# Extra TensorE matmuls at the end of the routing phase

A Trainium2 kernel in raw Bass, reviewed for correctness before it was run.

## The reference

~~~python
import jax, jax.numpy as jnp
from jax import lax
import numpy as np
D_MODEL = 1024
BATCH = 1
SEQ = 128
DEPTH = 2
DEC_BATCH = 1
DEC_SEQ = 512
PAST_LEN = 256
GRID_W = 64
MLA_HEADS = D_MODEL // 128
MLA_NOPE = 64
MLA_ROPE = 32
MLA_V = 64
MLA_Q_RANK = 384
MLA_KV_RANK = 256
ROPE_BASE = 10000.0
Q_BLOCK = 128
HG_HEADS = D_MODEL // 256
HG_DK = 64
HG_DV = 64
HG_CHUNK = 16
HG_Z_CLIP = 60.0
MASK_NEG = -1e30
RW_HEADS = D_MODEL // 256
RW_HD = 64
RW_W_RANK = 64
RW_A_RANK = 64
RW_G_RANK = 128
RW_GN_EPS = 64e-5
N_EXPERTS = 16
EXPERT_FF = 1024
EC_FACTOR = 2
MLA_WIDTH = MLA_HEADS * MLA_V
HG_KW = HG_HEADS * HG_DK
HG_WIDTH = HG_HEADS * HG_DV
RW_WIDTH = RW_HEADS * RW_HD
MIX_WIDTH = MLA_WIDTH + HG_WIDTH + RW_WIDTH
MLA_COLS = MLA_Q_RANK + MLA_KV_RANK + MLA_ROPE
HG_COLS = 3 * HG_KW + 2 * HG_WIDTH
RW_COLS = 3 * RW_WIDTH + 2 * RW_W_RANK + 2 * RW_A_RANK + RW_G_RANK
IN_COLS = MLA_COLS + HG_COLS + RW_COLS
DEEPNORM_ALPHA = (2 * DEPTH) ** 0.25
DEEPNORM_BETA = (8 * DEPTH) ** -0.25
LN_EPS = 1e-5
RMS_EPS = 1e-6
kernel_name = 'hybrid_mla_hgrn2_rwkv7_ec_diffusion_step'
def _split(a, sizes):
    return jnp.split(a, [int(i) for i in np.cumsum(sizes)[:-1]], axis=-1)
def _rmsnorm(x, g):
    xf = x.astype(jnp.float32)
    return (xf * lax.rsqrt(jnp.mean(xf * xf, -1, keepdims=True) + RMS_EPS) * g.astype(jnp.float32)).astype(x.dtype)
def _layernorm(x, g, b):
    xf = x.astype(jnp.float32)
    mu = jnp.mean(xf, -1, keepdims=True)
    var = jnp.mean(jnp.square(xf - mu), -1, keepdims=True)
    return ((xf - mu) * lax.rsqrt(var + LN_EPS) * g + b).astype(x.dtype)
def _modulation(cvec, ada_w, ada_b):
    m = jax.nn.silu(cvec) @ ada_w + ada_b
    return jnp.split(m[:, None, :], 6, axis=-1)
def _axial_rope(x):
    n_tok = x.shape[1]
    rows = n_tok // GRID_W
    quarter = MLA_ROPE // 4
    row = jnp.repeat(jnp.arange(rows), GRID_W)
    col = jnp.tile(jnp.arange(GRID_W), rows)
    pos = jnp.stack([row, col], axis=-1).astype(jnp.float32)
    inv_freq = ROPE_BASE ** (-jnp.arange(quarter, dtype=jnp.float32) / quarter)
    ang = (pos[:, :, None] * inv_freq).reshape((n_tok,) + (1,) * (x.ndim - 3) + (2, quarter))
    cos, sin = jnp.cos(ang), jnp.sin(ang)
    xa = x.astype(jnp.float32).reshape(x.shape[:-1] + (2, 2, quarter))
    x1, x2 = xa[..., 0, :], xa[..., 1, :]
    out = jnp.stack([x1 * cos - x2 * sin, x1 * sin + x2 * cos], axis=-2)
    return out.reshape(x.shape).astype(x.dtype)
def _mla_attend(q_nope, q_rope, k_nope, k_rope, v):
    bsz, n_q, n_h, _ = q_nope.shape
    nb = n_q // Q_BLOCK
    scale = (MLA_NOPE + MLA_ROPE) ** -0.5
    def blocks(a):
        return jnp.moveaxis(a.reshape((bsz, nb, Q_BLOCK) + a.shape[2:]), 1, 0)
    def attend_block(qb):
        qn, qr = qb
        s = jnp.einsum('bqhd,bkhd->bhqk', qn, k_nope) + jnp.einsum('bqhr,bkr->bhqk', qr, k_rope)
        pr = jax.nn.softmax(s.astype(jnp.float32) * scale, axis=-1).astype(v.dtype)
        return jnp.einsum('bhqk,bkhd->bqhd', pr, v)
    o = lax.map(attend_block, (blocks(q_nope), blocks(q_rope)))
    return jnp.moveaxis(o, 0, 1).reshape(bsz, n_q, n_h * MLA_V)
def _hgrn_chunk_scan(q, k, v, logf, s0):
    bsz, n_tok, n_h, _ = q.shape
    dv = v.shape[-1]
    nc = n_tok // HG_CHUNK
    def to_chunks(a):
        return a.reshape(bsz, nc, HG_CHUNK, n_h, a.shape[-1]).transpose(0, 3, 1, 2, 4)
    qc, kc, vc, gc = (to_chunks(a) for a in (q, k, v, logf))
    b = jnp.cumsum(gc, axis=3)
    b_last = b[:, :, :, -1:, :]
    causal = jnp.tril(jnp.ones((HG_CHUNK, HG_CHUNK), dtype=bool))[:, :, None]
    rel = jnp.where(causal, b[:, :, :, :, None, :] - b[:, :, :, None, :, :], MASK_NEG)
    att = jnp.einsum('bhntd,bhnsd,bhntsd->bhnts', qc, kc, jnp.exp(rel))
    o_intra = jnp.einsum('bhnts,bhnsv->bhntv', att, vc)
    kv_chunk = jnp.einsum('bhnsd,bhnsv->nbhdv', kc * jnp.exp(b_last - b), vc)
    decay_chunk = jnp.exp(b_last[:, :, :, 0, :]).transpose(2, 0, 1, 3)
    def step(s, inp):
        dec, kv = inp
        return dec[..., None] * s + kv, s
    s_final, s_start = lax.scan(step, s0, (decay_chunk, kv_chunk))
    o_inter = jnp.einsum('bhntd,nbhdv->bhntv', qc * jnp.exp(b), s_start)
    o = (o_intra + o_inter).transpose(0, 2, 3, 1, 4).reshape(bsz, n_tok, n_h, dv)
    return o, s_final
def _hgrn_mixer(cols, lb, norm_g, s0):
    f32 = jnp.float32
    bsz, n_tok, _ = cols.shape
    q, i, zf_fwd, zf_bwd, g = _split(cols.astype(f32), (HG_KW, HG_WIDTH, HG_KW, HG_KW, HG_WIDTH))
    def heads(a, d):
        return a.reshape(bsz, n_tok, HG_HEADS, d)
    qh = heads(jax.nn.silu(q), HG_DK)
    vh = heads(i, HG_DV)
    o_sum = jnp.zeros_like(vh)
    finals = []
    for d, zf in enumerate((zf_fwd, zf_bwd)):
        lb_d = lb[d].reshape(HG_HEADS, HG_DK)
        z = jnp.clip(heads(zf, HG_DK), -HG_Z_CLIP, HG_Z_CLIP)
        logf = jax.nn.log_sigmoid(z) + jnp.log1p(lb_d * jnp.exp(-z))
        kh = -jnp.expm1(logf)
        seq = (qh, kh, vh, logf)
        if d == 1:
            seq = tuple(t[:, ::-1] for t in seq)
        o, s_fin = _hgrn_chunk_scan(*seq, s0[:, d].astype(f32))
        if d == 1:
            o = o[:, ::-1]
        o_sum = o_sum + o
        finals.append(s_fin)
    o_n = o_sum * lax.rsqrt(jnp.mean(o_sum * o_sum, -1, keepdims=True) + RMS_EPS) * norm_g.astype(f32).reshape(HG_HEADS, HG_DV)
    out = (o_n * jax.nn.silu(heads(g, HG_DV))).reshape(bsz, n_tok, HG_WIDTH)
    return out.astype(cols.dtype), jnp.stack(finals, axis=1)
def _token_shift(a, mu):
    prev = jnp.pad(a[:, :-1], ((0, 0), (1, 0), (0, 0)))
    nxt = jnp.pad(a[:, 1:], ((0, 0), (0, 1), (0, 0)))
    return a + mu[0] * (prev - a) + mu[1] * (nxt - a)
def _rwkv_scan(r, w, k, v, kk, a, s0):
    def step(s, inp):
        r_t, w_t, k_t, v_t, kk_t, a_t = inp
        s_kk = jnp.einsum('bhvk,bhk->bhv', s, kk_t)
        s = s * w_t[:, :, None, :] - s_kk[..., None] * (kk_t * a_t)[:, :, None, :] + v_t[..., None] * k_t[:, :, None, :]
        return s, jnp.einsum('bhvk,bhk->bhv', s, r_t)
    xs = tuple(jnp.moveaxis(t, 1, 0) for t in (r, w, k, v, kk, a))
    s_final, y = lax.scan(step, s0, xs)
    return jnp.moveaxis(y, 0, 1), s_final
def _rwkv_mixer(cols, mu, w0, w2, a0, a2, g2, k_k, k_a, r_k, gn_w, gn_b, s0):
    f32 = jnp.float32
    bsz, n_tok, _ = cols.shape
    feat = _token_shift(cols.astype(f32), mu.astype(f32))
    r, k, v, wd_f, wd_b, ad_f, ad_b, gd = _split(feat, (RW_WIDTH,) * 3 + (RW_W_RANK,) * 2 + (RW_A_RANK,) * 2 + (RW_G_RANK,))
    def heads(a):
        return a.reshape(bsz, n_tok, RW_HEADS, RW_HD)
    gate = jax.nn.sigmoid(gd) @ g2.astype(f32)
    kk = heads(k * k_k.astype(f32))
    kk = kk * lax.rsqrt(jnp.maximum(jnp.sum(kk * kk, -1, keepdims=True), 1e-12))
    rh, vh = heads(r), heads(v)
    rk = r_k.astype(f32).reshape(RW_HEADS, RW_HD)
    y_sum = jnp.zeros_like(vh)
    bonus = jnp.zeros_like(vh)
    finals = []
    for d, (wd, ad) in enumerate(((wd_f, ad_f), (wd_b, ad_b))):
        w_log = -jnp.exp(-jax.nn.softplus(-(w0[d] + jnp.tanh(wd) @ w2[d])) - 0.5)
        aa = jax.nn.sigmoid(a0[d] + ad @ a2[d])
        kd = heads(k * (1.0 + (aa - 1.0) * k_a))
        seq = (rh, heads(jnp.exp(w_log)), kd, vh, kk, heads(aa))
        if d == 1:
            seq = tuple(t[:, ::-1] for t in seq)
        y, s_fin = _rwkv_scan(*seq, s0[:, d].astype(f32))
        if d == 1:
            y = y[:, ::-1]
        y_sum = y_sum + y
        finals.append(s_fin)
        bonus = bonus + jnp.sum(rh * kd * rk, -1, keepdims=True) * vh
    mu_y = jnp.mean(y_sum, -1, keepdims=True)
    var_y = jnp.mean(jnp.square(y_sum - mu_y), -1, keepdims=True)
    y_n = (y_sum - mu_y) * lax.rsqrt(var_y + RW_GN_EPS) * gn_w.reshape(RW_HEADS, RW_HD) + gn_b.reshape(RW_HEADS, RW_HD)
    out = (y_n + bonus).reshape(bsz, n_tok, RW_WIDTH) * gate
    return out.astype(cols.dtype), jnp.stack(finals, axis=1)
def _expert_choice(h, router, w1, w3, w2):
    bsz, n_tok, dm = h.shape
    xf = h.reshape(bsz * n_tok, dm)
    cap = EC_FACTOR * (bsz * n_tok) // N_EXPERTS
    aff = jax.nn.softmax((xf @ router).astype(jnp.float32), axis=-1)
    gate, idx = lax.top_k(aff.T, cap)
    xe = xf[idx]
    he = jax.nn.silu(jnp.einsum('ecd,edf->ecf', xe, w1)) * jnp.einsum('ecd,edf->ecf', xe, w3)
    ye = jnp.einsum('ecf,efd->ecd', he, w2) * gate[..., None].astype(h.dtype)
    y = jnp.zeros_like(xf).at[idx.reshape(-1)].add(ye.reshape(-1, dm))
    return y.reshape(bsz, n_tok, dm)
def _trunk_layer(x, mod, p, ctx):
    sh1, sc1, g1, sh2, sc2, g2 = mod
    bsz, n_tok, _ = x.shape
    h = x * (1 + sc1) + sh1
    cols = h @ p['w_in']
    mla_cols, hg_cols, rw_cols = _split(cols, (MLA_COLS, HG_COLS, RW_COLS))
    q_c, ckv, krope = _split(mla_cols, (MLA_Q_RANK, MLA_KV_RANK, MLA_ROPE))
    ckv = _rmsnorm(ckv, p['mla_kv_norm'])
    q = (_rmsnorm(q_c, p['mla_q_norm']) @ p['mla_w_uq']).reshape(bsz, n_tok, MLA_HEADS, MLA_NOPE + MLA_ROPE)
    q_nope, q_rope = q[..., :MLA_NOPE], q[..., MLA_NOPE:]
    if ctx is None:
        k_ckv, k_rope = ckv, krope
        hg_s0 = jnp.zeros((bsz, 2, HG_HEADS, HG_DK, HG_DV), jnp.float32)
        rw_s0 = jnp.zeros((bsz, 2, RW_HEADS, RW_HD, RW_HD), jnp.float32)
    else:
        ckv_c, krope_c, hg_s0, rw_s0 = ctx
        q_rope = _axial_rope(q_rope)
        k_ckv = jnp.concatenate([ckv_c.astype(ckv.dtype), ckv], axis=1)
        k_rope = jnp.concatenate([krope_c.astype(krope.dtype), _axial_rope(krope)], axis=1)
    kv = (k_ckv @ p['mla_w_ukv']).reshape(bsz, -1, MLA_HEADS, MLA_NOPE + MLA_V)
    mla_o = _mla_attend(q_nope, q_rope, kv[..., :MLA_NOPE], k_rope, kv[..., MLA_NOPE:])
    hg_o, hg_s = _hgrn_mixer(hg_cols, p['hg_lb'], p['hg_norm'], hg_s0)
    rw_o, rw_s = _rwkv_mixer(rw_cols, p['rw_mu'], p['rw_w0'], p['rw_w2'], p['rw_a0'], p['rw_a2'], p['rw_g2'],
                             p['rw_k_k'], p['rw_k_a'], p['rw_r_k'], p['rw_gn_w'], p['rw_gn_b'], rw_s0)
    mix = jnp.concatenate([mla_o, hg_o, rw_o], axis=-1) @ p['w_out']
    x = _layernorm(DEEPNORM_ALPHA * x + g1 * mix, p['ln_g'][0], p['ln_b'][0])
    h2 = x * (1 + sc2) + sh2
    ffn = _expert_choice(h2, p['router'], p['ex_w1'], p['ex_w3'], p['ex_w2'])
    x = _layernorm(DEEPNORM_ALPHA * x + g2 * ffn, p['ln_g'][1], p['ln_b'][1])
    return x, (ckv, krope, hg_s, rw_s)
def setup_inputs(seed: int = 0) -> dict:
    key = jax.random.key(seed)
    ks = iter(jax.random.split(key, 40))
    f32 = jnp.float32
    D = D_MODEL
    def nrm(shape, scale):
        return scale * jax.random.normal(next(ks), shape, f32)
    def unif(shape, lo, hi):
        return jax.random.uniform(next(ks), shape, f32, lo, hi)
    return {
        'x_prompt': nrm((BATCH, SEQ, D), 1.0),
        'x_sample': nrm((DEC_BATCH, DEC_SEQ, D), 1.0),
        'cache_ckv': nrm((DEC_BATCH, DEPTH, PAST_LEN, MLA_KV_RANK), 1.0),
        'cache_krope': nrm((DEC_BATCH, DEPTH, PAST_LEN, MLA_ROPE), 1.0),
        'state_hgrn': nrm((DEC_BATCH, DEPTH, 2, HG_HEADS, HG_DK, HG_DV), 0.5),
        'state_rwkv': nrm((DEC_BATCH, DEPTH, 2, RW_HEADS, RW_HD, RW_HD), 0.5),
        'c': nrm((DEC_BATCH, D), 1.0),
        'c_ctx': nrm((D,), 1.0),
        'ada_w': nrm((DEPTH, D, 6 * D), D ** -0.5),
        'ada_b': nrm((DEPTH, 6 * D), 0.02),
        'w_in': nrm((DEPTH, D, IN_COLS), D ** -0.5),
        'mla_q_norm': 1.0 + nrm((DEPTH, MLA_Q_RANK), 0.02),
        'mla_w_uq': nrm((DEPTH, MLA_Q_RANK, MLA_HEADS * (MLA_NOPE + MLA_ROPE)), MLA_Q_RANK ** -0.5),
        'mla_kv_norm': 1.0 + nrm((DEPTH, MLA_KV_RANK), 0.02),
        'mla_w_ukv': nrm((DEPTH, MLA_KV_RANK, MLA_HEADS * (MLA_NOPE + MLA_V)), MLA_KV_RANK ** -0.5),
        'hg_lb_logits': nrm((DEPTH, 2, HG_KW), 0.1),
        'hg_norm': 1.0 + nrm((DEPTH, HG_WIDTH), 0.02),
        'rw_mu': unif((DEPTH, 2, RW_COLS), 0.0, 0.5),
        'rw_w0': unif((DEPTH, 2, RW_WIDTH), -5.0, -0.5),
        'rw_w2': nrm((DEPTH, 2, RW_W_RANK, RW_WIDTH), 0.1 * RW_W_RANK ** -0.5),
        'rw_a0': nrm((DEPTH, 2, RW_WIDTH), 0.1),
        'rw_a2': nrm((DEPTH, 2, RW_A_RANK, RW_WIDTH), RW_A_RANK ** -0.5),
        'rw_g2': nrm((DEPTH, RW_G_RANK, RW_WIDTH), RW_G_RANK ** -0.5),
        'rw_k_k': 0.85 + nrm((DEPTH, RW_WIDTH), 0.02),
        'rw_k_a': 1.0 + nrm((DEPTH, RW_WIDTH), 0.02),
        'rw_r_k': nrm((DEPTH, RW_WIDTH), 0.1),
        'rw_gn_w': 1.0 + nrm((DEPTH, RW_WIDTH), 0.02),
        'rw_gn_b': nrm((DEPTH, RW_WIDTH), 0.01),
        'w_out': nrm((DEPTH, MIX_WIDTH, D), MIX_WIDTH ** -0.5 * DEEPNORM_BETA),
        'ln_g': 1.0 + nrm((DEPTH, 2, D), 0.02),
        'ln_b': nrm((DEPTH, 2, D), 0.02),
        'router': nrm((DEPTH, D, N_EXPERTS), D ** -0.5),
        'ex_w1': nrm((DEPTH, N_EXPERTS, D, EXPERT_FF), D ** -0.5),
        'ex_w3': nrm((DEPTH, N_EXPERTS, D, EXPERT_FF), D ** -0.5),
        'ex_w2': nrm((DEPTH, N_EXPERTS, EXPERT_FF, D), EXPERT_FF ** -0.5 * DEEPNORM_BETA),
    }
def reference(x_prompt, x_sample, cache_ckv, cache_krope, state_hgrn, state_rwkv, c, c_ctx,
              ada_w, ada_b, w_in, mla_q_norm, mla_w_uq, mla_kv_norm, mla_w_ukv,
              hg_lb_logits, hg_norm, rw_mu, rw_w0, rw_w2, rw_a0, rw_a2, rw_g2,
              rw_k_k, rw_k_a, rw_r_k, rw_gn_w, rw_gn_b, w_out, ln_g, ln_b,
              router, ex_w1, ex_w3, ex_w2):
    lb_w = jax.nn.softmax(hg_lb_logits.astype(jnp.float32), axis=0)
    hg_lb = jnp.maximum(jnp.cumsum(lb_w, axis=0) - lb_w[:1], 0.0)
    y_p, y_s = x_prompt, x_sample
    ckv_l, kr_l, hg_l, rw_l = [], [], [], []
    for l in range(DEPTH):
        p = {
            'w_in': w_in[l], 'mla_q_norm': mla_q_norm[l], 'mla_w_uq': mla_w_uq[l],
            'mla_kv_norm': mla_kv_norm[l], 'mla_w_ukv': mla_w_ukv[l],
            'hg_lb': hg_lb[l], 'hg_norm': hg_norm[l],
            'rw_mu': rw_mu[l], 'rw_w0': rw_w0[l], 'rw_w2': rw_w2[l], 'rw_a0': rw_a0[l], 'rw_a2': rw_a2[l],
            'rw_g2': rw_g2[l], 'rw_k_k': rw_k_k[l], 'rw_k_a': rw_k_a[l], 'rw_r_k': rw_r_k[l],
            'rw_gn_w': rw_gn_w[l], 'rw_gn_b': rw_gn_b[l],
            'w_out': w_out[l], 'ln_g': ln_g[l], 'ln_b': ln_b[l],
            'router': router[l], 'ex_w1': ex_w1[l], 'ex_w3': ex_w3[l], 'ex_w2': ex_w2[l],
        }
        y_p, (ckv, kr, hg_s, rw_s) = _trunk_layer(y_p, _modulation(c_ctx[None, :], ada_w[l], ada_b[l]), p, None)
        ckv_l.append(ckv)
        kr_l.append(kr)
        hg_l.append(hg_s.astype(x_prompt.dtype))
        rw_l.append(rw_s.astype(x_prompt.dtype))
        ctx = (cache_ckv[:, l], cache_krope[:, l], state_hgrn[:, l], state_rwkv[:, l])
        y_s, _ = _trunk_layer(y_s, _modulation(c, ada_w[l], ada_b[l]), p, ctx)
    return (y_p, y_s, jnp.stack(ckv_l, axis=1), jnp.stack(kr_l, axis=1), jnp.stack(hg_l, axis=1), jnp.stack(rw_l, axis=1))
_drawn_inputs = setup_inputs
def setup_inputs(seed=0):
    import zlib
    import numpy as np
    out = dict(_drawn_inputs(seed))
    spreads = {}
    factors = {'cache_ckv': 6.522,
     'cache_krope': 8.0,
     'state_hgrn': 8.0,
     'state_rwkv': 8.0,
     'mla_q_norm': 8.0,
     'mla_kv_norm': 2.864,
     'hg_norm': 8.0,
     'rw_w2': 3.071,
     'rw_gn_w': 8.0,
     'rw_gn_b': 38.991}
    for name, (base, spread) in spreads.items():
        noise = np.random.default_rng([zlib.crc32(name.encode()), seed]).standard_normal(out[name].shape)
        drawn = base * np.exp(spread * noise) if base else spread * noise
        out[name] = __import__('jax').numpy.asarray(drawn.astype(out[name].dtype))
    for name, factor in factors.items():
        out[name] = (out[name] * factor).astype(out[name].dtype)
    return out
~~~

## The kernel before

This version passed the check below.

Parts that the change does not touch are left out, as marked.

~~~python
from contextlib import ExitStack
import numpy as np
import concourse.bass as bass
from concourse import mybir
F32 = mybir.dt.float32
U32 = mybir.dt.uint32
ALU = mybir.AluOpType
ACT = mybir.ActivationFunctionType
AX = mybir.AxisListType.X
P = 128
DEPTH, DM, NPR, NSM = 2, 1024, 128, 512
NTOK = NPR + NSM
TILES = NTOK // P
KD = DM // P
PAST = 256
GRID_W = 64
NH, NOPE, ROPE, DV = 8, 64, 32, 64
QK = NOPE + ROPE
QR, KVR = 384, 256
MLA_COLS = QR + KVR + ROPE
HH, HD = 4, 64
HG0 = MLA_COLS
RW0 = HG0 + 5 * HH * HD
NRW = 9
NE, FF = 16, 1024
CAPS, CAPP = 2 * NSM // NE, 2 * NPR // NE
CAP = CAPS + CAPP
ORDER = ((0, CAPS, 1), (CAPS, CAP, 0))
C = 64
NCH = NTOK // C
ARENA = 43264
LV = 7
LVR = 8
ALPHA = float((2 * DEPTH) ** 0.25)
SCALE = float(QK) ** -0.5
PAD = NTOK + 3
TOKC = MLA_COLS + HH * HD
HGT = 6
WRING = 6
def pad_at(n):
    return n + 1 + (n >= NPR)
def constants():
# ... lines 43 to 91 left out
    return {
        "ident": np.eye(P, dtype=np.float32), "rwl": rwl.reshape(P, -1), "hgf": hgf, "rwm": rwm.reshape(P, -1),
        "blk": blk, "rope": rope.reshape(P, -1), "rot": rot, "turned": turned, "reset": reset.reshape(P, -1), "iota": iota,
        "base": base,
    }
PC = {}
# ... lines 98 to 102 left out
NPC = _n
# ... lines 104 to 140 left out
OUTS = [("y_p", (1, NPR, DM)), ("y_s", (1, NSM, DM)), ("n_ckv", (1, DEPTH, NPR, KVR)), ("n_kr", (1, DEPTH, NPR, ROPE)),
# ... lines 142 to 156 left out
def program(nc, d, o, depth=DEPTH):
    ctx = ExitStack()
    used = []
    with ctx:
        def sb(name, shape, dt=F32):
            return ctx.enter_context(nc.sbuf_tensor(name, shape, dt))
        def sem(name):
            s = ctx.enter_context(nc.semaphore(name))
            used.append(s)
            return s
        x = sb("x_sb", [P, TILES, DM])
        ident = sb("ident_sb", [P, P])
        rwl = sb("rwl_sb", [P, 2, LVR * C])
        rwm = sb("rwm_sb", [P, 2, P])
# ... lines 171 to 183 left out
        ps = ctx.enter_context(nc.psum_tensor("ps", [P, 8, 512], F32))
        mod_d = nc.dram_tensor("mod_d", (6, 2, KD, P), F32, kind="Internal").ap()
        h2_d = nc.dram_tensor("h2_d", (NTOK, DM), F32, kind="Internal").ap()
        ctx_d = nc.dram_tensor("ctx_d", (2, NE * CAPP), F32, kind="Internal").ap()
        def part(at, *shape, rows=P, dt=F32):
# ... lines 189 to 195 left out
            return v, at + n
        hT, a0 = part(0, KD, NTOK)
        mixT = hT
        hgT, a1 = part(a0, HGT, NTOK)
        rwT, a2 = part(a1, NRW, PAD)
# ... lines 201 to 209 left out
        S = {n: sem(n) for n in ("ld_cond", "st_y")}
        S.update({n: ctx.enter_context(nc.semaphore(n)) for n in ("ld_const", "ld_x0", "ld_x1", "ld_wo0") + EXPERT_WEIGHT_SEMS + MODULATION_WEIGHT_SEMS})
        e = Shared()
        e.nc, e.d, e.o, e.x, e.ident = nc, d, o, x, ident
        e.rwl = rwl[:, :, :].rearrange("p a (j n) -> p a j n", j=LVR)
        e.rwm, e.blk, e.rope, e.rot, e.reset = rwm, blk, rope, rot, reset
        e.scT, e.lball, e.lb, e.oml, e.modc, e.pcol = scT, lball, lb, oml, modc, pcol
        e.prow, e.eps, e.ps, e.mod_d, e.h2_d, e.ctx_d, e.part = prow, eps, ps, mod_d, h2_d, ctx_d, part
        e.hT, e.mixT, e.hgT, e.rwT, e.tok, e.gT, e.a0 = hT, mixT, hgT, rwT, tok, gT, a0
        e.a1, e.a2, e.FREE, e.chains, e.count, e.chain = a1, a2, FREE, chains, count, chain
        e.done = done
        e.S, e.mod_l = S, 0
        with nc.Block() as block:
# ... lines 223 to 226 left out
            def _(sp):
                sp.dma_start(cv, d["cvec"]).then_inc(S["ld_cond"], 16)
                sp.dma_start(lg.rearrange("p a b -> p (a b)"), d["lb"]).then_inc(S["ld_cond"], 16)
                for n in range(RING):
                    load_chunk(e, sp, n)
                for dst, src in ((ident, "ident"), (blk, "blk"), (rot, "rot")):
                    sp.dma_start(dst[:, :], d[src]).then_inc(S["ld_const"], 16)
                sp.dma_start(rwl[:, :, :].rearrange("p a b -> p (a b)"), d["rwl"]).then_inc(S["ld_const"], 16)
# ... lines 235 to 285 left out
        for l in range(depth):
            e.l = l
            for f, names in PHASES:
                if f is phase_modulation and l:
                    continue
                own = {name: nc.alloc_semaphore(name=f"{name}") for name in names}
                e.S = {**S, **own}
                f(e)
                for s in last:
                    nc.release_semaphore(s)
                last[:] = own.values()
            clear_all(last)
            for s in last:
                nc.release_semaphore(s)
            last[:] = []
MODULATION_SEMS = (
    "ld_adab", "mod_out", "mod_in", "ada_ps", "ada_row", "modt", "ld_par",
)
MODULATION_WEIGHT_SEMS = ("ld_ada0", "ld_ada1", "ld_ada2", "ld_ada3")
RING = 4
PAIR = (slice(0, 2), slice(C, C + 2))
# ... lines 307 to 317 left out
def modulation_steps(e):
# ... lines 319 to 333 left out
    def tensor(pe):
# ... lines 335 to 344 left out
        pe.wait_ge(S["mod_in"], 16)
        nc.tensor.transpose(ps[:, 6, 0:32], mt, e.ident[0:32, 0:32]).then_inc(S["modt"], 1)
    def rows(dve, s):
        if s == 0:
# ... lines 349 to 379 left out
PROJECT_SEMS = (
    "ld_tokw", "pj_ps", "pj_act", "pj_dve", "ld_wt0", "ld_wt1", "ld_wt2", "ld_wt3", "ld_wt4", "ld_wt5",
)
def phase_project(e):
# ... lines 384 to 386 left out
    NT = HGT + NRW + 2
    spans = ((0, 512), (512, MLA_COLS), (MLA_COLS, TOKC))
    groups = [("x", t, h) for t in range(TILES) for h in range(2)]
    NX = len(groups)
    groups += [("T", c, g) for c in range(NT) for g in (1, 0)]
    groups += [("tok", t, s) for t in range(TILES) for s in range(3)]
    with nc.Block() as block:
# ... lines 394 to 403 left out
        def _(pe):
            for n, (kind, a, b) in enumerate(groups):
# ... lines 406 to 410 left out
                if kind == "x":
                    for k in range(4):
                        kk = 4 * b + k
                        i = nc.tensor.transpose(ps[:, n % 8, k * P:(k + 1) * P], e.x[:, a, kk * P:(kk + 1) * P], e.ident[:, :])
                elif kind == "T":
                    pe.wait_ge(S[f"ld_wt{a % WRING}"], 16 * (a // WRING + 1))
                    c0, c1 = (NPR, NTOK) if b else (0, NPR)
                    for k in range(KD):
                        i = nc.tensor.matmul(ps[:, n % 8, 0:c1 - c0], ring[:, a % WRING, k, :], e.hT[:, k, c0:c1],
                                             start=k == 0, stop=k == KD - 1)
                else:
                    pe.wait_ge(S["ld_tokw"], 16)
                    c0, c1 = spans[b]
                    for k in range(KD):
                        i = nc.tensor.matmul(ps[:, n % 8, 0:c1 - c0], e.hT[:, k, a * P:(a + 1) * P], tokw[:, k, c0:c1],
                                             start=k == 0, stop=k == KD - 1)
                i.then_inc(S["pj_ps"], 1)
# ... lines 428 to 442 left out
        def _(act):
            for n in range(0, len(groups), 2):
                act.wait_ge(S["pj_ps"], n + 1)
                kind, a, b = groups[n]
                if kind == "x":
                    g = 1 if a else 0
                    for k in range(4):
                        kk = 4 * b + k
                        i = nc.scalar.activation(e.hT[:, kk, a * P:(a + 1) * P], ps[:, n % 8, k * P:(k + 1) * P], ACT.Identity,
                                                 bias=e.modc[:, g, 0, kk:kk + 1], scale=e.modc[:, g, 1, kk:kk + 1])
                else:
# ... lines 454 to 457 left out
        def _(dve):
# ... lines 459 to 461 left out
            for n in range(1, len(groups), 2):
                dve.wait_ge(S["pj_ps"], n + 1)
                kind, a, b = groups[n]
                if kind == "x":
                    g = 1 if a else 0
                    for k in range(4):
                        kk = 4 * b + k
                        i = nc.vector.tensor_scalar(e.hT[:, kk, a * P:(a + 1) * P], ps[:, n % 8, k * P:(k + 1) * P],
                                                    e.modc[:, g, 1, kk:kk + 1], e.modc[:, g, 0, kk:kk + 1], ALU.mult, ALU.add)
                else:
# ... lines 472 to 475 left out
ATTENTION_SEMS = (
# ... lines 477 to 480 left out
def phase_attention(e):
    nc, d, o, l, S, ps, tok = e.nc, e.d, e.o, e.l, e.S, e.ps, e.tok
    NKEY = NTOK + PAST
    KT = NKEY // P
# ... lines 485 to 502 left out
    U = len(units)
# ... lines 504 to 508 left out
    FREED = 4
    freed = (0, 2, 3)
    halves = ((slice(0, NOPE), NPR + PAST, NKEY), (slice(NOPE, P), 0, NPR + PAST))
    with nc.Block() as block:
# ... lines 513 to 545 left out
        def _(pe):
            for t in range(TILES):
# ... lines 548 to 550 left out
                for k in range(3):
                    i = nc.tensor.transpose(ps[:, 2 * (t % 4), k * P:(k + 1) * P], tok[:, t, k * P:(k + 1) * P], e.ident[:, :])
                i.then_inc(S["tq_ps"], 1)
            pe.wait_ge(S["ld_mla"], 80)
            for t in range(KT):
# ... lines 556 to 562 left out
                for k in range(2):
                    nc.tensor.transpose(ps[:, 2 * (t % 4) + 1, k * P:(k + 1) * P], src[:, k * P:(k + 1) * P], e.ident[:, :])
                nc.tensor.transpose(ps[0:ROPE, 2 * (t % 4) + 1, 2 * P:3 * P], src[:, KVR:KVR + ROPE],
                                    e.ident[:, :]).then_inc(S["tk_ps"], 1)
            pe.wait_ge(S["tk_ev"], KT)
            pe.wait_ge(S["tq_ev"], TILES)
            for t in range(KT):
# ... lines 570 to 573 left out
                i.then_inc(S["v_ps"], 1)
            nc.tensor.matmul(ps[NOPE:QK, 6, :], e.rot[NOPE:QK, :], Kh[NOPE:QK, 0, NPR + PAST:], start=True, stop=True
                             ).then_inc(S["krot_ps"], 1)
            for g in range(3):
                head_product(pe, 0, g)
            def scores(i):
# ... lines 580 to 589 left out
                m = nc.tensor.matmul(ps[:, 2 * (i % 2), 0:min(512, c1 - c0)], QT[:, h % 2, t * P:(t + 1) * P],
                                     Kh[:, h % 2, c0:min(c0 + 512, c1)], start=True, stop=True)
                if c1 - c0 > 512:
                    m = nc.tensor.matmul(ps[:, 2 * (i % 2) + 1, 0:c1 - c0 - 512], QT[:, h % 2, t * P:(t + 1) * P],
                                         Kh[:, h % 2, c0 + 512:c1], start=True, stop=True)
                m.then_inc(S["sc_ps"], 1)
            def attend(i):
# ... lines 597 to 610 left out
            for i, (h, t) in enumerate(units):
# ... lines 612 to 623 left out
                for k in range((c1 - c0) // P):
                    m = nc.tensor.transpose(ps[:, 4 + k // 4, (k % 4) * P:(k % 4 + 1) * P], pr[:, i % 2, k * P:(k + 1) * P],
                                            e.ident[:, :])
                m.then_inc(S["pt_ps"], 1)
            attend(U - 1)
            for t in range(TILES):
# ... lines 630 to 633 left out
                for k in range(4):
                    m = nc.tensor.transpose(ps[:, t % 4, k * P:(k + 1) * P], tok[:, t, k * P:(k + 1) * P], e.ident[:, :])
                m.then_inc(S["mo_ps"], 1)
        @block.scalar
# ... lines 638 to 771 left out
HGRN_SEMS = (
# ... lines 773 to 775 left out
def phase_hgrn(e):
    nc, d, o, l, S, ps, tok = e.nc, e.d, e.o, e.l, e.S, e.ps, e.tok
    HP = P // 2
# ... lines 779 to 804 left out
    U = len(units)
    last = ((4, 0), (1, 1))
    NG = 5
# ... lines 808 to 864 left out
    with nc.Block() as block:
# ... lines 866 to 930 left out
        def _(pe):
            def scores(u):
                t, dr = units[u]
                cols = slice(t * P, (t + 1) * P)
                def level(hp, j, dst):
                    keys = kT[:, 2 * dr + hp, cols] if j == 1 else KL[dr][:, j - 2, hp, :]
                    return nc.tensor.matmul(dst, keys, q_level(u, j - 1, hp), start=True, stop=True)
                pe.wait_ge(S[f"lv{dr}"], u // 2 + 1)
                for g in range(NG):
                    if u:
                        pe.wait_ge(S["at_sb"], NG * (u - 1) + g + 1)
                    if g < 4:
                        two = ps[:, g, :].rearrange("p (b n) -> p b n", b=2)
                        if g % 2 == 0:
                            nc.tensor.matmul(two[:, :, 0:P], kT[:, 2 * dr + g // 2, cols], qz[:, g // 2, :, cols], start=True, stop=True)
                            where = ((1, P), (2, P + HP))
                        else:
# ... lines 948 to 954 left out
            def out(u):
# ... lines 956 to 964 left out
                for hp in range(2):
                    whole = ps[:, 5 + u % 2, hp * P:(hp + 1) * P]
                    if t:
                        nc.tensor.matmul(whole, Sst[dr][:, k % 2, hp].rearrange("p b v -> p (b v)"), QF[dr][:, k % 2, hp, :],
                                         start=True, stop=False)
                    pe.wait_ge(S["at_sb"], NG * (u + 1))
                    for j in range(LV + 1):
# ... lines 972 to 985 left out
            for u, (t, dr) in enumerate(units):
                scores(u)
                if (t, dr) not in last:
                    if u:
                        pe.wait_ge(S["st_new"], u)
                    for a in range(2):
                        m = nc.tensor.transpose(ps[:, 7, a * P:(a + 1) * P], KR[dr][:, a, :], e.ident[:, :])
                    m.then_inc(S["kr_ps"], 1)
                if u:
                    out(u - 1)
                if (t, dr) not in last:
                    pe.wait_ge(S["kr_sb"], u + 1)
                    for hh in range(HH):
                        m = nc.tensor.matmul(ps[HD * (hh % 2):HD * (hh % 2) + HD, 7, 2 * P + (hh // 2) * HD:2 * P + (hh // 2 + 1) * HD],
                                             KRt[dr][:, hh // 2, HD * (hh % 2):HD * (hh % 2) + HD],
                                             tok[:, t, vcol + hh * HD:vcol + (hh + 1) * HD], start=True, stop=True)
                    m.then_inc(S["kv_ps"], 1)
            out(U - 1)
            pe.wait_ge(S["hg_sq"], 1)
            for p in range(2):
                nc.tensor.matmul(ps[:, 2 * p, :], e.blk[:, :], sq[:, 0:4, p, :], start=True, stop=True)
                nc.tensor.matmul(ps[:, 2 * p + 1, 0:P], e.blk[:, :], sq[:, 4, p, :], start=True, stop=True
                                 ).then_inc(S["hg_ss"], 1)
        @block.vector
# ... lines 1010 to 1102 left out
ADA_SLOTS, ADA_PIECES = 4, 16
AROWS = (slice(C, C + 2), slice(96, 98))
RWKV_SEMS = (
# ... lines 1106 to 1112 left out
def phase_rwkv(e):
    nc, d, o, l, S, ps = e.nc, e.d, e.o, e.l, e.S, e.ps
    R = slice(0, NTOK)
    HI, LO = slice(C, P), slice(0, C)
# ... lines 1117 to 1119 left out
    F = e.rwT[:, :, 0:NTOK]
# ... lines 1121 to 1166 left out
    DECAY = -float(np.exp(-0.5))
    steps = [(0, 1), (1, 0)] + [(2 + i, NCH - 1 - i) for i in range(NCH - 2)]
    NS = len(steps)
    LVC = 5
# ... lines 1171 to 1175 left out
    def blockrow(c):
        return slice(C * (c % 2), C * (c % 2) + C)
    first = (True, False) + (True,) * 4 + (False,) * 4
    pc = e.pcol
    def col(name, i):
# ... lines 1181 to 1189 left out
    with nc.Block() as block:
# ... lines 1191 to 1358 left out
        def _(pe):
            def modulate(s):
                pe.wait_ge(S["ld_ab"], 16)
                for i in range(4 * s, 4 * s + 4):
                    pe.wait_ge(S[f"ld_ap{i % ADA_SLOTS}"], 16 * (i // ADA_SLOTS + 1))
                    for k in range(2):
                        for c in range(2):
                            m = nc.tensor.matmul(gate_sums(s)[c], e.scT[:, 2 * (i % 4) + k, :], ada[i % ADA_SLOTS][:, c, k, :],
                                                 start=i % 4 == 0 and k == 0, stop=False, skip_group_check=True)
                    m.then_inc(S["ap_ps"], 1)
                for c in range(2):
                    r = C + 2 * s + c
                    m = nc.tensor.matmul(gate_sums(s)[c], e.ident[C:C + 8, r:r + 1].to_broadcast([8, 2]), abias[C:C + 8],
                                         start=False, stop=True, skip_group_check=True)
                m.then_inc(S["ap_sum"], 1)
            pe.wait_ge(S["rw_th"], 1)
            for p in range(2):
                pe.wait_ge(S["rw_ksq"], p + 1)
                for i, (c0, c1) in enumerate(cut):
                    nc.tensor.matmul(ps[:, 4 + 2 * p + i, 0:c1 - c0], e.blk[:, :], ksq(p)[:, c0:c1], start=True, stop=True
                                     ).then_inc(S["kn_ps"], 1)
            pe.wait_ge(S["ld_rw"], 64)
            for n, (w, dr, pair, i) in enumerate(lora):
# ... lines 1382 to 1386 left out
                nc.tensor.matmul(ps[:, n % 8, 0:c1 - c0], wwa[:, dr, w, pair * P:(pair + 1) * P], F[:, 6 + w, c0:c1],
                                 start=True, stop=True).then_inc(S["lo_ps"], 1)
            pe.wait_ge(S["lo_ev"], len(lora))
            pe.wait_ge(S["rw_sg"], 1)
            for t in range(TILES):
                m = nc.tensor.matmul(ps[:, 4 + t // 2, (t % 2) * 256:(t % 2 + 1) * 256], F[:, 8, t * P:(t + 1) * P], g2, start=True, stop=True)
            m.then_inc(S["ga_ps"], 1)
            for n in range(TILES):
                if n >= 2:
                    pe.wait_ge(S["vt_ev"], 2 * (n - 1))
                for i in range(2):
                    for p in range(2):
                        nc.tensor.transpose(ps[LO, 2 * (n % 2), i * 256 + p * P:i * 256 + (p + 1) * P], F[:, 4 + p, ck(2 * n + i)],
                                            e.ident[:, :])
                for p in range(2):
                    m = nc.tensor.transpose(ps[:, 2 * (n % 2) + 1, p * P:(p + 1) * P], F[:, 4 + p, n * P:(n + 1) * P], e.ident[:, :])
                m.then_inc(S["vt_ps"], 1)
            modulate(0)
# ... lines 1405 to 1408 left out
            for t in range(TILES):
                for p in range(2):
                    m = nc.tensor.matmul(ps[:, 6, 256 + t * HH + 2 * p:256 + t * HH + 2 * p + 2], F[:, 6 + p, t * P:(t + 1) * P], e.blk[:, 0:P:C],
                                         start=True, stop=True)
            m.then_inc(S["bo_ps"], 1)
            modulate(2)
# ... lines 1415 to 1418 left out
            def products(t):
# ... lines 1420 to 1422 left out
                for w in range(2):
                    for dp in range(4):
                        for cpar, rows in enumerate((LO, HI)):
                            c = 2 * t + cpar
                            for par, r in enumerate((LO, HI)):
                                keys, reads = KB[r, dp, c, 1, :], AR[r, dp, 0, ck(c)]
                                m = nc.tensor.matmul(ps[rows, (2 if w else 6) + par, dp * C:(dp + 1) * C], keys if w else reads,
                                                     reads if w else keys, start=True, stop=True)
                                if w and dp == 3:
                                    m.then_inc(S["pr_ps"], 1)
            def inner(n):
# ... lines 1434 to 1441 left out
                for u in range(2 * HH):
                    ln, h = divmod(u, HH)
                    for r in (LO, HI):
                        m = nc.tensor.matmul(ps[r, 4 + n % 2, u * C:(u + 1) * C], Mj[r, n % 4, ln, h, :], X[r, t, ln, h, :],
                                             start=True, stop=True)
                        if u == 2 * HH - 1:
                            m.then_inc(S["t1_ps"], 1)
            def outer(n):
# ... lines 1450 to 1453 left out
                if j < LVC - 1:
                    if n:
                        pe.wait_ge(S["xu"], n)
                    for u in range(2 * HH):
                        ln, h = divmod(u, HH)
                        for r in (LO, HI):
                            m = nc.tensor.matmul(ps[r, 0, u * C:(u + 1) * C], Yst[r, t, ln, h, :], T1[r, n % 2, ln, h, :],
                                                 start=True, stop=True)
                            if u == 2 * HH - 1:
                                m.then_inc(S["dx_ps"], 1)
                if n:
                    pe.wait_ge(S["xy"], n)
                for u in range(2 * HH):
                    ln, h = divmod(u, HH)
                    for r in (LO, HI):
                        m = nc.tensor.matmul(ps[r, 1, u * C:(u + 1) * C], T1[r, n % 2, ln, h, :], Yst[r, t, ln, h, :],
                                             start=True, stop=True)
                        if u == 2 * HH - 1:
                            m.then_inc(S["dxy_ps"], 1)
# ... lines 1473 to 1482 left out
            def matrices(s):
# ... lines 1484 to 1487 left out
                for dp in range(4):
                    c = chunks[dp // 2]
                    for par, r in enumerate((LO, HI)):
                        m = nc.tensor.matmul(ps[:, par, dp * P:(dp + 1) * P], KB[r, dp, c].rearrange("p a b -> p (a b)"),
                                             AR[r, dp, :, ck(c)], start=True, stop=True)
                        if dp == 3:
                            m.then_inc(S["m_ps"], 1)
                for dp in range(4):
                    m = nc.tensor.transpose(ps[:, 4, dp * P:(dp + 1) * P], KB[:, dp, chunks[dp // 2]].rearrange("p a b -> p (a b)"),
                                            e.ident[:, :])
                m.then_inc(S["kb_ps"], 1)
            def with_state(b, chunks, w, s, sem):
                for pair in range(2):
                    both = [(dr, 2 * dr + pair, c, ps[blockrow(c), b, pair * P:(pair + 1) * P]) for dr, c in enumerate(chunks)]
                    for dr, dp, c, dst in both:
                        nc.tensor.matmul(dst, AR[:, dp, w, ck(c)], Sm[:, dp].rearrange("p a b -> p (a b)"), start=True, stop=False,
                                         skip_group_check=True)
                    for par in range(2):
                        for dr, dp, c, dst in both:
                            u = 2 * dp + par
                            m = nc.tensor.matmul(dst[:, par * HD:(par + 1) * HD], M[:, s % 2, u, w * C:(w + 1) * C], VU[:, s % 2, u, :],
                                                 start=False, stop=True, skip_group_check=True)
                            if pair == 1 and par == 1:
                                m.then_inc(sem, 1)
            matrices(0)
            for s, chunks in enumerate(steps):
# ... lines 1514 to 1520 left out
                for h in range(HH):
                    for dr, c in enumerate(chunks):
                        m = nc.tensor.matmul(ps[HI, 5 + dr, h * HD:(h + 1) * HD], Yst[blockrow(c), c // 2, dr, h % 2 * 2 + h // 2, :],
                                             RH[blockrow(c), h, :], start=True, stop=True)
                        if h == HH - 1:
                            m.then_inc(S["u_ps"], 1)
# ... lines 1527 to 1530 left out
                for dp in range(4):
                    m = nc.tensor.matmul(ps[:, 7, dp * P:(dp + 1) * P], KBt[:, s % 2, dp, :],
                                         VU[:, s % 2, 2 * dp:2 * dp + 2, :].rearrange("p a b -> p (a b)"), start=True, stop=True)
                m.then_inc(S["rs_ps"], 1)
                with_state(3, chunks, 1, s, S["y_ps"])
            pe.wait_ge(S["rw_sfin"], 1)
            for dp in range(4):
                m = nc.tensor.transpose(ps[:, 6, dp * P:(dp + 1) * P], Sfin[:, dp].rearrange("p a b -> p (a b)"), e.ident[:, :])
            m.then_inc(S["fin_ps"], 1)
            pe.wait_ge(S["ap_in"], 16)
            pe.wait_ge(S["kb_sb"], NS)
            nc.tensor.transpose(ps[:, 4, 0:C], mt, e.ident[0:C, 0:C]).then_inc(S["ap_t"], 1)
            pe.wait_ge(S["rw_out"], 1)
            for k in range(2):
                for t in range(TILES):
                    m = nc.tensor.transpose(ps[:, 2 * k + t // 4, (t % 4) * P:(t % 4 + 1) * P], ys[:, t, k * P:(k + 1) * P], e.ident[:, :])
                m.then_inc(S["ro_ps"], 1)
        @block.vector
# ... lines 1549 to 1744 left out
OUTPUT_SEMS = (
# ... lines 1746 to 1804 left out
WG, WP = 6, 4
QUARTERS = 4 * NE
FREED_GATES = QUARTERS - WG
# ... lines 1808 to 1814 left out
    r["xe"], z = e.part(z, 2, DM, rows=CAP)
    r["xT"], z = e.part(z, 2, KD, CAP)
    r["hs"], z = e.part(z, 2, 2, CAP)
    r["he"], z = e.part(z, 2, KD, CAP)
    r["yS"], z = e.part(z, KD, P)
    r["yX"], z = e.part(z, KD, P)
    r["yP"], z = e.part(z, DM)
    r["yC"], z = e.part(z, DM)
    r["GP"], z = e.part(z, NSM)
    r["GC"], z = e.part(z, NPR)
    r["kept"] = z
    for n, w in (("iP", NE // 2), ("gP", NE // 2), ("iC", 2), ("gC", 2)):
        r[n], z = e.part(z, w)
    r["iu"], z = e.part(z, NE, rows=CAP, dt=U32)
    r["iota"], z = e.part(z, NTOK)
    first = ARENA - WG * 4096 - WP * 2048
    assert z <= first, z
    r["early"] = gate_place(0)
    r["w2"] = e.part(first, WP, KD, 256)[0]
    r["w13"] = [e.part(gate_place(q), 2, KD, 256)[0] for q in range(WG)]
    return r
def gather_tokens(e, x, mem):
    e.nc.gpsimd.indirect_dma_start(mem["xe"][:, x % 2, :], None, e.h2_d,
                                   bass.IndirectOffsetOnAxis(ap=mem["iu"][:, x:x + 1], axis=0)).then_inc(e.S[f"ld_x{x % 2}"], 16)
def norm2_rows(e):
    return e.part(0, 2, DM)[0]
def load_w13(e, sp, q, mem):
    sp.dma_start(mem["w13"][q % WG].rearrange("p a k n -> p (a k n)"), e.d["ex_w13"][e.l, q // 4, q % 4].rearrange("p a k n -> p (a k n)")
                 ).then_inc(e.S[f"ld_e{q % WG}"], 16)
def load_w2(e, sp, q, mem):
    sp.dma_start(mem["w2"][:, q % WP].rearrange("p k n -> p (k n)"), e.d["ex_w2"][e.l, q // 4, q % 4].rearrange("p k n -> p (k n)")
                 ).then_inc(e.S[f"ld_f{q % WP}"], 16)
ROUTE_SEMS = (
    "ld_rt", "rx_ps", "rx_act", "rx_dve", "lg_ps", "lg_c", "lg_e", "aff", "af_ps", "top", "ti_ps", "iu", "ctx_out",
)
def phase_route(e):
    nc, d, l, S, ps = e.nc, e.d, e.l, e.S, e.ps
    mem = expert_memory(e)
    iu, iota, iP, gP = (mem[k] for k in ("iu", "iota", "iP", "gP"))
    hT, z = e.part(0, KD, NTOK)
    rt, z = e.part(z, KD, NE)
    lg, z = e.part(z, TILES, NE)
    mx, z = e.part(z, TILES)
    aT, z = e.part(z, NTOK, rows=NE)
    val, z = e.part(z, CAP, rows=NE)
    pos, z = e.part(z, CAP, rows=NE, dt=U32)
    pf, z = e.part(z, CAP, rows=NE)
    base, z = e.part(z, CAP, rows=NE)
    assert z <= mem["kept"]
    NG = 2 * TILES
    with nc.Block() as block:
        @block.sync
        def _(sp):
            e.clear_last(sp)
            sp.dma_start(rt, d["router"][l]).then_inc(S["ld_rt"], 16)
            sp.dma_start(base, d["base"]).then_inc(S["ld_rt"], 16)
            sp.dma_start(iota, d["iota"]).then_inc(S["ld_rt"], 16)
            load_w13(e, sp, WG - 1, mem)
            for q in range(WP):
                load_w2(e, sp, q, mem)
            sp.wait_ge(S["ld_rt"], 48)
            sp.wait_ge(S["top"], 1)
            for n, src in enumerate((pf, val)):
                sp.dma_start(e.ctx_d[n].rearrange("(e r) -> e r", r=CAPP), src[:, CAPS:CAP]).then_inc(S["ctx_out"], 16)
            sp.wait_ge(S["ctx_out"], 32)
        @block.gpsimd
        def _(pool):
            pool.wait_ge(S["iu"], 1)
            for x in range(2):
                gather_tokens(e, x, mem)
        @block.tensor
        def _(pe):
            for n in range(NG):
                t, b = divmod(n, 2)
                if n >= 8:
                    pe.wait_ge(S["rx_dve" if n % 2 else "rx_act"], (n - 8) // 2 + 1)
                for k in range(4):
                    kk = 4 * b + k
                    m = nc.tensor.transpose(ps[:, n % 8, k * P:(k + 1) * P], e.x[:, t, kk * P:(kk + 1) * P], e.ident[:, :])
                m.then_inc(S["rx_ps"], 1)
            pe.wait_ge(S["rx_act"], TILES)
            pe.wait_ge(S["rx_dve"], TILES)
            pe.wait_ge(S["ld_rt"], 48)
            for t in range(TILES):
                for k in range(KD):
                    m = nc.tensor.matmul(ps[:, 0, t * NE:(t + 1) * NE], hT[:, k, t * P:(t + 1) * P], rt[:, k, :],
                                         start=k == 0, stop=k == KD - 1)
            m.then_inc(S["lg_ps"], 1)
            pe.wait_ge(S["aff"], 1)
            for t in range(TILES):
                m = nc.tensor.transpose(ps[0:NE, 1 + t // 4, (t % 4) * P:(t % 4 + 1) * P], lg[:, t, :], e.ident[:, :])
            m.then_inc(S["af_ps"], 1)
            pe.wait_ge(S["top"], 1)
            nc.tensor.transpose(ps[0:CAP, 3, 0:NE], pf, e.ident[0:NE, 0:NE])
            nc.tensor.transpose(ps[0:CAP, 3, NE:2 * NE], val, e.ident[0:NE, 0:NE]).then_inc(S["ti_ps"], 1)
        @block.scalar
        def _(act):
            for n in range(0, NG, 2):
                t, b = divmod(n, 2)
                g = 1 if t else 0
                act.wait_ge(S["rx_ps"], n + 1)
                for k in range(4):
                    kk = 4 * b + k
                    m = nc.scalar.activation(hT[:, kk, t * P:(t + 1) * P], ps[:, n % 8, k * P:(k + 1) * P], ACT.Identity,
                                             bias=e.modc[:, g, 3, kk:kk + 1], scale=e.modc[:, g, 4, kk:kk + 1])
                m.then_inc(S["rx_act"], 1)
            act.wait_ge(S["lg_c"], 1)
            nc.scalar.activation(lg, lg, ACT.Exp).then_inc(S["lg_e"], 1)
        @block.vector
        def _(dve):
            v = e.chain("dve", dve)
            for n in range(1, NG, 2):
                t, b = divmod(n, 2)
                g = 1 if t else 0
                dve.wait_ge(S["rx_ps"], n + 1)
                for k in range(4):
                    kk = 4 * b + k
                    m = nc.vector.tensor_scalar(hT[:, kk, t * P:(t + 1) * P], ps[:, n % 8, k * P:(k + 1) * P],
                                                e.modc[:, g, 4, kk:kk + 1], e.modc[:, g, 3, kk:kk + 1], ALU.mult, ALU.add)
                m.then_inc(S["rx_dve"], 1)
            dve.wait_ge(S["lg_ps"], 1)
            v.link(nc.vector.tensor_copy(lg, ps[:, 0, 0:TILES * NE].rearrange("p (a b) -> p a b", a=TILES)))
            m3 = mx.rearrange("p (n o) -> p n o", o=1).to_broadcast([P, TILES, NE])
            v.link(nc.vector.reduce_max(mx, lg, AX))
            v.link(nc.vector.tensor_tensor(lg, lg, m3, ALU.subtract))
            dve.sem_inc(S["lg_c"], 1)
            dve.wait_ge(S["lg_e"], 1)
            v.link(nc.vector.reduce_sum(mx, lg, AX))
            v.link(nc.vector.reciprocal(mx, mx))
            v.link(nc.vector.tensor_tensor(lg, lg, m3, ALU.mult))
            dve.sem_inc(S["aff"], 1)
            dve.wait_ge(S["af_ps"], 1)
            v.link(nc.vector.tensor_copy(aT, ps[0:NE, 1:3, :].rearrange("p a b -> p (a b)")[:, 0:NTOK]))
            for c0, c1, k0, k1 in ((NPR, NTOK, 0, CAPS), (0, NPR, CAPS, CAP)):
                for k in range(k0, k1, 8):
                    v.link(nc.vector.max(val[:, k:k + 8], aT[:, c0:c1]))
                    v.link(nc.vector.max_index(pos[:, k:k + 8], val[:, k:k + 8], aT[:, c0:c1]))
                    if k + 8 < k1:
                        v.link(nc.vector.match_replace(aT[:, c0:c1], val[:, k:k + 8], aT[:, c0:c1], -1.0))
            v.link(nc.vector.tensor_copy(pf, pos))
            dve.wait_ge(S["ld_rt"], 48)
            v.link(nc.vector.tensor_tensor(pf, pf, base, ALU.add))
            dve.sem_inc(S["top"], 1)
            dve.wait_ge(S["ti_ps"], 1)
            nc.vector.tensor_copy(iu, ps[0:CAP, 3, 0:NE]).then_inc(S["iu"], 1)
            for src, dP in ((ps[:, 3, 0:NE], iP), (ps[:, 3, NE:2 * NE], gP)):
                two = src.rearrange("p (n b) -> p b n", b=2)
                for b in range(2):
                    v.add(nc.vector.tensor_copy(dP[b * CAPS:(b + 1) * CAPS, :], two[0:CAPS, b]))
            v.join()
            e.done("dve", v)
EXPERTS_SEMS = (
    "ld_nc", "ld_n2", "xe_used", "xt_ps", "xt_sb", "xm", "xa", "g_sb", "gc_sb", "pr_ps", "pr_sb", "yt_ps", "yt_sb", "yx_ps", "yx_sb",
    "sc_ev", "sp_ps", "he", "hs", "h_ps",
)
EXPERT_WEIGHT_SEMS = ("ld_e0", "ld_e1", "ld_e2", "ld_e3", "ld_e4", "ld_e5", "ld_f0", "ld_f1", "ld_f2", "ld_f3")
def phase_experts(e):
    nc, d, l, S, ps, x_sb = e.nc, e.d, e.l, e.S, e.ps, e.x
    mem = expert_memory(e)
    w13, w2, xe, xT, hs, he, yS, yX, yP, yC, GP, GC, iP, gP, iC, gC, iota = (mem[k] for k in (
        "w13", "w2", "xe", "xT", "hs", "he", "yS", "yX", "yP", "yC", "GP", "GC", "iP", "gP", "iC", "gC", "iota"))
    NI = NE // 2
    HALF = NI // 2
    blocks = [(t, h) for t in range(1, TILES) for h in range(2)]
    NB = len(blocks)
    def sample_blocks(i):
        return NB * i + 2 * (i // HALF)
    def context_blocks(g):
        return NB * HALF * (g + 1) + 2 * g
    def gated(j):
        return ps[:, 2 + j % 2, 0:4 * CAP].rearrange("p (f a n) -> p f a n", f=2, a=2)
    def product(j):
        return ps[:, 4 + j % 2, 0:2 * CAP].rearrange("p (b n) -> p b n", b=2)
    with nc.Block() as block:
        @block.sync
        def _(sp):
            e.clear_last(sp)
            for n, dst in enumerate((iC, gC)):
                for g in range(2):
                    sp.dma_start(dst[:, g:g + 1], e.ctx_d[n, g * P:(g + 1) * P].rearrange("(p o) -> p o", o=1)).then_inc(S["ld_nc"], 16)
            for q in range(QUARTERS):
                if q + WG < QUARTERS:
                    sp.wait_ge(S["h_ps"], q + 1)
                    load_w13(e, sp, q + WG, mem)
                if q >= WP:
                    sp.wait_ge(S["pr_ps"], q - WP + 1)
                    load_w2(e, sp, q, mem)
            sp.wait_ge(S["xe_used"], NE)
            load_norm_rows(e, sp, 1, norm2_rows(e), S["ld_n2"])
            if l + 1 < e.depth:
                e.mod_l = l + 1
# ... lines 2006 to 2015 left out
        def _(pe):
            def turn_tokens(x):
# ... lines 2018 to 2022 left out
                for k in range(KD):
                    m = nc.tensor.transpose(ps[:, k // 4, (k % 4) * CAP:(k % 4 + 1) * CAP], xe[:, x % 2, k * P:(k + 1) * P],
                                            e.ident[0:CAP, 0:CAP])
                m.then_inc(S["xt_ps"], 1)
            def gate(x, j):
# ... lines 2028 to 2054 left out
            def turn_pair(i):
# ... lines 2056 to 2058 left out
                for b in range(KD):
                    m = nc.tensor.transpose(ps[:, 6 + b // 4, (b % 4) * P:(b % 4 + 1) * P], yS[:, b, :], e.ident[:, :])
                m.then_inc(S["yt_ps"], 1)
            def turn_context(g):
                pe.wait_ge(S["xe_used"], NI + 2 if g == 0 else NE)
                for b in range(KD):
                    m = nc.tensor.transpose(ps[:, b // 4, (b % 4) * P:(b % 4 + 1) * P], yX[:, b, :], e.ident[:, :])
                m.then_inc(S["yx_ps"], 1)
            def scatter(i):
                pe.wait_ge(S["g_sb"], i + 1)
                pe.wait_ge(S["yt_sb"], 2 * i + 2)
                for k, (t, h) in enumerate(blocks):
# ... lines 2071 to 2073 left out
                    nc.tensor.matmul(ps[:, 6 + h, :], GP[:, (t - 1) * P:t * P], yP[:, h * 512:(h + 1) * 512],
                                     start=True, stop=True).then_inc(S["sp_ps"], 1)
            def scatter_context(g):
                pe.wait_ge(S["gc_sb"], g + 1)
                pe.wait_ge(S["yx_sb"], g + 1)
                for h in range(2):
                    pe.wait_ge(S["sc_ev"], context_blocks(g) + h - 1)
                    nc.tensor.matmul(ps[:, 6 + h, :], GC, yC[:, h * 512:(h + 1) * 512],
                                     start=True, stop=True).then_inc(S["sp_ps"], 1)
            turn_tokens(0)
            for x in range(NE):
# ... lines 2085 to 2217 left out
BY_POOL = 3
# ... lines 2219 to 2291 left out
PHASES = [
# ... lines 2293 to 2296 left out
def kernel(**inputs):
# ... lines 2298 to 2303 left out
    for name, a in layout(inputs).items():
        arrays[f"in_{name}"] = a
        d[name] = nc.dram_tensor(f"in_{name}", a.shape, _mybir.dt.from_np(a.dtype), kind="ExternalInput").ap()
    for name, shape in OUTS:
        o[name] = nc.dram_tensor(f"out_{name}", shape, _mybir.dt.float32, kind="ExternalOutput").ap()
# ... lines 2309 to 2312 left out
~~~

## The change

After its last transposes in `phase_route`, TensorE waits while the top-k indices are evacuated and the first tokens are gathered. The change fills that wait with three full-width fp32 matmuls of `e.ident` against resident `hT` columns, written to PSUM banks 5 to 7. The results are not used. The aim is to keep the PE array busy, so that its clock stays up when the expert phase starts.

~~~diff
--- before.py
+++ after.py
@@ -1906,8 +1906,10 @@
             m.then_inc(S["af_ps"], 1)
             pe.wait_ge(S["top"], 1)
             nc.tensor.transpose(ps[0:CAP, 3, 0:NE], pf, e.ident[0:NE, 0:NE])
             nc.tensor.transpose(ps[0:CAP, 3, NE:2 * NE], val, e.ident[0:NE, 0:NE]).then_inc(S["ti_ps"], 1)
+            for k in range(3):
+                nc.tensor.matmul(ps[:, 5 + k, :], e.ident[:, :], hT[:, k, 0:512], start=True, stop=True)
         @block.scalar
         def _(act):
             for n in range(0, NG, 2):
                 t, b = divmod(n, 2)
~~~

## The check

The check is the build for the chip, then a run in the instruction-level simulator with its race detector on. The run must end, and the outputs must be finite and agree with the reference within bounds. The ways it can end:

A. it passes
B. a data race: two accesses to the same memory (SBUF, PSUM or DRAM) that nothing orders, a PSUM bank conflict among them
C. a semaphore race: a wait that different increments can meet, or an increment or clear that is not ordered with a wait and can change what the wait sees
D. deadlock or hang: instructions wait on each other for ever, whether the build finds the cycle, the simulator stops, or the run times out
E. NaN or inf turns up in an output or on the way
F. wrong values: finite, but they differ from the reference by more than the check allows
G. a read of memory that was never written or still holds another tile's data, or an access out of bounds
H. the build refuses the kernel: no space, an operand or instruction that the hardware rules do not allow, or a check of the builder such as low-precision accumulation
I. the chip stops the program with an error

## The review, before the run

**PSUM banks 5, 6, 7.** In this phase they are used only by the token transposes, `ps[:, n % 8, ...]` with n = 5, 6, 7. ScalarE and VectorE evacuate those. TensorE has already passed `pe.wait_ge(S["rx_act"], TILES)` and `pe.wait_ge(S["rx_dve"], TILES)`, so every reader is finished. While the new matmuls run, VectorE reads only bank 3 (`ps[0:CAP, 3, 0:NE]`, `ps[:, 3, NE:2 * NE]`). There is no bank conflict inside the phase. In `phase_experts` banks 4 to 7 are first rewritten by TensorE itself, in program order and with `start=True` in the products shown. Safe.

**Shapes and dtypes.** The stationary operand is 128×128 fp32 and the moving operand is `hT[:, k, 0:512]`. The output is 128×512 fp32, exactly one 2 KiB bank. `start=True, stop=True` makes each matmul a single group. Legal.

**Semaphores.** The new matmuls neither wait nor increment. `ti_ps` still reaches 1 from the transpose of `val`. No count changes, so there is no new deadlock and no semaphore race.

**Uninitialised data, NaN, values.** All eight `hT` planes are written by the ten rx groups before TensorE passes the two waits. The outputs of the new matmuls are never read, so they alone cannot alter a result.

**The arena under `hT`.** This place deserves the least trust. `hT, z = e.part(0, KD, NTOK)` occupies columns 0 to 5119, with plane k starting at 640k. The new reads cover columns 0–511, 640–1151 and 1280–1791 on all 128 partitions.

The expert buffers share the low arena; `assert z <= mem["kept"]` shows the routing scratch is meant to overlay them. The line that sets the starting `z` of `expert_memory` is not shown, but it can be bounded:
- `xe` to `GC` take 2048 + 1280 + 320 + 1280 + 4·1024 + 512 + 128 = 9664 columns.
- `iP` to `iota` add 8 + 8 + 2 + 2 + 16 + 640 = 676, giving 10340.
- `first` is 43264 − 24576 − 8192 = 10496, and `assert z <= first` must hold.

So `xe` starts somewhere in columns 0 to 156. Column 0 is likely, because `norm2_rows` sits at 0 and its load waits for `xe_used`. Wherever it starts in that range, `xe[:, 0, :]` overlaps the reads of planes 0 and 1, and `xe[:, 1, :]` overlaps plane 2 (from column 0, plane 1 too), on partitions 0 to 79.

**Who writes `xe`, and when.** In this same phase the Pool queue runs `pool.wait_ge(S["iu"], 1)` and then `gather_tokens(e, x, mem)` for x = 0 and 1. The chain to the gather is: PE transposes → `ti_ps` → VectorE `tensor_copy(iu, ...)` → `iu` → gather.

Before the change the last reads of `hT` were the logit matmuls. They are ordered ahead of the gather through `lg_ps`, `aff`, `top` and `iu`. The new reads come after the instruction that increments `ti_ps`, so this chain does not cover them. TensorE's own program order puts them after `ti_ps`, and nothing in the Pool block waits for TensorE again.

The end of the block cannot help, because the gathers are issued inside it. The DMA write of `xe` and the matmul read of `hT` are therefore unordered accesses to the same SBUF bytes.

**Is it only theoretical?** The window is real. The gather needs only one small VectorE copy plus descriptor generation, while three 512-column fp32 matmuls are running. Even if the reads usually win, no semaphore says so. A detector that follows ordering should report the pair. The discarded products mean wrong values would not be the first symptom.

**Other neighbours.** `xT` and later expert buffers start at column 2048 or above, beyond the last new read at 1791. The `w13` and `w2` prefetches live at `first` (10496) or above. Safe.

Chances: A 6%, B 88%, C 1%, D 1%, E 1%, F 1%, G 1%, H 1%, I 0%.

Forecast: B.

## The result

The version failed with a data race.

~~~text
RaceCondition: Single-core race (core 0)
WRITE(arena) without proper synchronization with prior op READ(arena) which is PE instruction #3916, but this WRITE is only synchronized with PE instructions through #3915. The current op is SDMA packets on SWDGE queue 0 (qPoolDynamic) engines 0,1,2,3,4,5,6,7,8,9,10,11,12,13,14,15 (#0 on engine 0).
Prior Instruction I-8587 :  PE Matmult out=[dt.float32@ps_set+2560:[[4096, 128], [1, 512]]] in=[dt.float32@arena_set:[[43264, 128], [1, 512]], dt.float32@ident_sb_set:[[128, 128], [1, 128]]] start_tensor_calc=True stop_tensor_calc=True tile_size=(128, 128) tile_position=(0, 0) 
Current Instruction I-8487 :  PL DMACopy out=[dt.float32@arena_set:[[43264, 80], [1, 1024]]] in=[dt.float32@h2_d_set:[[1024, 640], [1, 1024]], dt.uint32@arena_set+9684:[[43264, 80], [1, 1]], R[Pool_last_index_8485]] queue=qPoolDynamic mode=Copy oob_is_err=True cce_op=AluOpType.bypass single_packet=False ant_dge_precooked=False  update:S[ld_x0]+=16
~~~

## The repair

A later version passed the same check. Against the failing version:

~~~diff
--- before.py
+++ after.py
@@ -1902,19 +1902,19 @@
             m.then_inc(S["lg_ps"], 1)
             pe.wait_ge(S["aff"], 1)
             for t in range(TILES):
                 m = nc.tensor.transpose(ps[0:NE, 1 + t // 4, (t % 4) * P:(t % 4 + 1) * P], lg[:, t, :], e.ident[:, :])
             m.then_inc(S["af_ps"], 1)
             pe.wait_ge(S["top"], 1)
             nc.tensor.transpose(ps[0:CAP, 3, 0:NE], pf, e.ident[0:NE, 0:NE])
             nc.tensor.transpose(ps[0:CAP, 3, NE:2 * NE], val, e.ident[0:NE, 0:NE]).then_inc(S["ti_ps"], 1)
             for k in range(3):
-                nc.tensor.matmul(ps[:, 5 + k, :], e.ident[:, :], hT[:, k, 0:512], start=True, stop=True)
+                nc.tensor.matmul(ps[:, 5 + k, :], e.ident[:, :], e.x[:, k, 0:512], start=True, stop=True)
         @block.scalar
         def _(act):
             for n in range(0, NG, 2):
                 t, b = divmod(n, 2)
                 g = 1 if t else 0
                 act.wait_ge(S["rx_ps"], n + 1)
                 for k in range(4):
                     kk = 4 * b + k
                     m = nc.scalar.activation(hT[:, kk, t * P:(t + 1) * P], ps[:, n % 8, k * P:(k + 1) * P], ACT.Identity,
~~~

## Why

**The fault.** The added line reads `hT[:, k, 0:512]` as its moving operand. It is placed after the last TensorE instruction that the rest of the phase waits for:

`nc.tensor.transpose(ps[0:CAP, 3, NE:2 * NE], val, e.ident[0:NE, 0:NE]).then_inc(S["ti_ps"], 1)`

`hT` comes from `e.part(0, KD, NTOK)` and lies at arena column 0, in the same bytes as the expert buffer `xe`. In this phase the Pool queue waits with `pool.wait_ge(S["iu"], 1)` and then issues `gather_tokens(e, x, mem)`, which writes `xe[:, x % 2, :]`.

The chain that releases the gather is:

1. TensorE transposes `val` and increments `ti_ps`.
2. VectorE waits for `ti_ps`, copies into `iu` and increments `iu`.
3. Pool waits for `iu` and issues the indirect DMA.

Everything TensorE did up to the `ti_ps` increment is ordered before the gather. The three new matmuls come later in TensorE's program, carry no increment, and nothing in the Pool block waits for them.

**The message.**
- The earlier operation writes `ps_set+2560`. With 512 columns per bank, 2560 is bank 5, so it is the matmul of k = 0. It reads `arena_set:[[43264, 128], [1, 512]]`, columns 0 to 511 on 128 partitions.
- The later operation writes `arena_set:[[43264, 80], [1, 1024]]` and updates `ld_x0`. It is the gather into `xe[:, 0, :]`, columns 0 to 1023 on 80 partitions.
- Its index operand is at `arena_set+9684`. From `xe` to `GC` there are 9664 columns, and `iP`, `gP`, `iC`, `gC` add 20, so `expert_memory` starts `xe` at column 0.
- "synchronized with PE instructions through #3915" against a read at #3916 fits the code order: the `val` transpose, which increments `ti_ps`, stands directly before the first new matmul.

By the same arithmetic, plane 1 (640 to 1151) overlaps both halves of `xe`, and plane 2 (1280 to 1791) overlaps `xe[:, 1, :]`. The run stopped at the first pair and reports none of these.

**The repair.** The only changed line replaces `hT[:, k, 0:512]` with `e.x[:, k, 0:512]`. `e.x` is `x_sb`, a separate SBUF tensor of shape `[P, TILES, DM]`, not part of the arena. k = 0, 1, 2 stays below `TILES` = 5, and 512 stays below `DM`.

The printed lines of `phase_route` only read `e.x`. The gather and the matmuls no longer share a byte, so this cures the race rather than hiding it. The position of the matmuls, the missing increment, the banks `5 + k` and the Pool block are unchanged, so none of them was the fault without the shared arena bytes.

**Not settled.** The printed lines do not show where `x_sb` is next written or what orders that write after the new reads. That the later version passed is the evidence for it. The message does not say in which layer the pair arose, and no timing is shown, so whether the extra matmuls help the clock is open.

## On a chip

Probably no damage to the outputs: the gather's write does not depend on the matmul, and the matmul could only read a mix of old and new bytes into products that are never used. This rests on the code, and on the repaired version passing with the same writes to banks 5 to 7; no chip run is shown. If the products were used, the same missing order could give wrong values.

## The review in hindsight

The review was right, and named the exact pair: the new `hT` reads against the gather into `xe`. Two steps decided it. It worked out where `xe` lies although the starting line was left out, bounding it to columns 0 to 156 with `assert z <= first`. It then followed the wait chain and saw that "The new reads come after the instruction that increments `ti_ps`, so this chain does not cover them."

It also judged rightly that the discarded products made wrong values an unlikely first symptom.

One small overstatement: it said banks 4 to 7 "are first rewritten by TensorE itself, in program order". For bank 5 only the view `product(j)` is printed, and the instructions that fill it are left out; its remark on `start=True` was limited to the products shown. The later version kept the same banks and passed, so the forecast did not suffer.

## What to carry to other kernels

When an instruction is added after the last semaphore increment of an engine's block, list the buffers it reads as well as those it writes: no waiter on that increment is held for it. In an arena that is overlaid by hand, work out the column range of each operand and look for a later tenant, such as a prefetch or gather already issued in the same phase. Unused results do not make a read harmless to an ordering check; ask who next rewrites the bytes it reads, and whether the signal that releases that writer can be raised before the read has completed.
